# A change to a kernel

A Trainium2 kernel in Tile for eight cores. Each change is traced through the code before it is run; then its result is given, and at the end why.

## The inputs

From the reference program:

~~~python
D_MODEL = 1024
BATCH = 1
SEQ = 1024
DEPTH = 2
CHUNK = 64
N_META = 16
HEAD_DIM = 64
N_GROUPS = 4
GROUP_W = D_MODEL // N_GROUPS
MIX_W = N_GROUPS * GROUP_W
CONV_K = 3
SWA_HEADS = GROUP_W // HEAD_DIM
SWA_KV_HEADS = SWA_HEADS // 2
SWA_GQA = SWA_HEADS // SWA_KV_HEADS
SWA_WINDOW = 128
SWA_WIN_CHUNKS = SWA_WINDOW // CHUNK
ROPE_THETA = 500000.0
ROPE_DIMS = HEAD_DIM // 4
RET_HEADS = GROUP_W // HEAD_DIM
RET_THETA = 10000.0
RET_EPS = 1e-6
RWKV_HEADS = GROUP_W // HEAD_DIM
DECAY_LORA = 32
A_LORA = 32
V_LORA = 32
G_LORA = 64
RWKV_GN_EPS = 64e-5
D_FF = 256 * round(8 * D_MODEL / 3 / 256)
LN_EPS = 1e-5
ALPHA = (2 * DEPTH) ** 0.25
BETA = (8 * DEPTH) ** -0.25
CONV_P = 3 * GROUP_W
SWA_P = SWA_HEADS * HEAD_DIM + 2 * SWA_KV_HEADS * HEAD_DIM
RET_P = 4 * GROUP_W
RWKV_SIZES = (GROUP_W, GROUP_W, GROUP_W, DECAY_LORA, A_LORA, G_LORA)
RWKV_P = sum(RWKV_SIZES)
IN_SIZES = (CONV_P, SWA_P, RET_P, RWKV_P)
IN_P = sum(IN_SIZES)
~~~

The reference program's inputs, by name, type and shape, before any split over the cores:

~~~text
x: bfloat16 [1, 1024, 1024]
meta_tokens: bfloat16 [16, 1024]
ln_in_g: bfloat16 [1024]
ln_in_b: bfloat16 [1024]
w_in: bfloat16 [2, 1024, 3200]
conv_w: bfloat16 [2, 3, 256]
swa_sinks: bfloat16 [2, 4]
rwkv_mu: bfloat16 [2, 896]
rwkv_w0: bfloat16 [2, 256]
rwkv_w_up: bfloat16 [2, 32, 256]
rwkv_a0: bfloat16 [2, 256]
rwkv_a_up: bfloat16 [2, 32, 256]
rwkv_g_up: bfloat16 [2, 64, 256]
rwkv_k_k: bfloat16 [2, 256]
rwkv_k_a: bfloat16 [2, 256]
rwkv_r_k: bfloat16 [2, 4, 64]
rwkv_gn_w: bfloat16 [2, 256]
rwkv_gn_b: bfloat16 [2, 256]
rwkv_v0: bfloat16 [1, 256]
rwkv_v_down: bfloat16 [1, 256, 32]
rwkv_v_up: bfloat16 [1, 32, 256]
w_out: bfloat16 [2, 1024, 1024]
ln1_g: bfloat16 [2, 1024]
ln1_b: bfloat16 [2, 1024]
ffn_w_up: bfloat16 [2, 1024, 5632]
ffn_conv_w: bfloat16 [2, 3, 5632]
ffn_w_down: bfloat16 [2, 2816, 1024]
ln2_g: bfloat16 [2, 1024]
ln2_b: bfloat16 [2, 1024]
~~~

## The kernel

This version passes the check below. Parts that the changes do not touch are left out, as marked.

~~~python
import ml_dtypes
import numpy as np
import concourse.bass as bass
from concourse import mybir
BF = mybir.dt.bfloat16
F32 = mybir.dt.float32
AF = mybir.ActivationFunctionType
OP = mybir.AluOpType
AX = mybir.AxisListType
DBG = None
NT = 144
PF = 16
ALPHA = 4.0 ** 0.25
GROUPS = [list(range(8))]
LEVELS = (4, 8, 16, 32, 64)
NEG = -1e30
RING = 10
DECAY = -float(np.exp(-0.5)) * 0.5
def input_shard_spec():
    return {}
def _gammas():
    return 1.0 - 2.0 ** (-5.0 - np.arange(4, dtype=np.float64))
def _pack(parts):
    off, cols = {}, []
    pos = 0
    for name, a in parts:
        a = np.asarray(a, np.float32).reshape(128, -1)
        off[name] = (pos, a.shape[1])
        pos += a.shape[1]
        cols.append(a)
    return off, np.concatenate(cols, axis=1)
# ... lines 32 to 42 left out
    bo = (i // 64 == t // 64).astype(np.float32)
# ... lines 44 to 136 left out
        soff, sm = _pack([("m0", m0), ("m1", 1.0 - m0), ("rc", rc), ("bm", bm),
                          ("eps", np.full((128, 1), 1e-5)), ("epsr", np.full((128, 1), 1e-6)),
                          ("epsg", np.full((128, 1), 64e-5)),
                          ("kb", np.full((128, 1), 0.5 * np.log(65536.0) + np.log(0.5)))])
        smalls.append(sm)
    return off, np.stack(tabs), soff, np.stack(smalls)
def kernel(tc, ins, outs):
    nc = tc.nc
    V, S, G, T = nc.vector, nc.scalar, nc.gpsimd, nc.tensor
# ... lines 146 to 153 left out
    pid_v = nc.vector.partition_id()
    prev_s = (pid_s + 7) % 8
    prev_v = nc.vector.snap((pid_v + 7) % 8)
    def dep(inst, on):
        tc.add_manual_dep(inst.ins, on.ins.name, mybir.DependencyInfo(mybir.DependencyClass.Sync, mybir.DependencyReason.DATA), reason="hold")
    def after(inst, *deps):
        for d in deps:
            if d is not None:
                tc.add_manual_dep(inst.ins, d.ins.name, mybir.DependencyInfo(mybir.DependencyClass.NoSync, mybir.DependencyReason.DATA), reason="table order")
        return inst
    from contextlib import ExitStack
    with ExitStack() as es:
# ... lines 166 to 169 left out
        NB = {"bk": 3, "bs": 2, "acc": 3}
        def bank(dt=F32, tag="bk"):
            if dt == F32:
                return pp.tile([128, 512], F32, name=tag, tag=tag, bufs=NB[tag])
            return pp.tile([128, 1024], BF, name=tag + "b", tag=tag, bufs=NB[tag])
        def abank():
            return bank(F32, "acc")[:, 0:3 * NT].rearrange("p (a t) -> p a t", t=NT)
        ALIAS = {}
# ... lines 178 to 198 left out
        def at(name, shape, dt=BF, bufs=1):
            tag, bufs = ALIAS.get(name, (name, bufs))
            return ap.tile(shape, dt, name=name, tag=tag, bufs=bufs)
        def dump(name, t):
            if DBG is not None:
                DBG(nc, name, t)
        le0 = S.preload_act_table_set("natural_log_exp_and_others")
        xa_ = wp.tile([128, 4096], BF, name="wring", tag="wring", bufs=RING)
# ... lines 207 to 209 left out
        sm = cp.tile([128, stab.shape[2]], F32, name="sm")
        cbi = cp.tile([128, 128], BF, name="cbi")
        cb = cp.tile([128, ctab.shape[1] - 128], BF, name="cb")
        tb = cp.tile([128, ttab.shape[2]], BF, name="tb")
        lor = cp.tile([128, 2, 6, 128], BF, name="lor")
        vdn = cp.tile([128, 2, 32], BF, name="vdn")
        vup = cp.tile([32, 256], BF, name="vup")
        G.memset(lor[:], 0.0)
        ident = cbi[:]
        S.dma_start(out=cbi[:], in_=ctab_d[:, 0:128])
        nc.sync.dma_start(out=sm[:], in_=stab_d[bass.ds(pid_s, 1), :, :].rearrange("a p f -> p (a f)"))
        nc.sync.dma_start(out=xm[16:32, :], in_=ins["x"][0, bass.ds(prev_s * 128 + 112, 16), :])
        def C(name):
            o, n = coff[name]
            return ident if name == "ident" else cb[:, o - 128:o - 128 + n]
        def SM(name, k=0):
            o, n = soff[name]
            return sm[:, o + k:o + k + 1]
        def TB(name):
            o, n = toff[name]
            return tb[:, o:o + n]
        r128 = lambda a: a.rearrange("l (r f) -> (l r) f", f=128)
        one = lambda a: a.rearrange("(r f) -> r f", f=128)
# ... lines 233 to 241 left out
        def load_params(nm_, rows, eng):
# ... lines 243 to 251 left out
            pc = cp.tile([128, n], F32, name=f"prm{nm_}")
# ... lines 253 to 256 left out
        S.dma_start(out=xm[0:16, :], in_=ins["meta_tokens"][:, :])
        prm["A"] = load_params("A", rowsA, [nc.sync, S])
        def PR(l, nm, k=0, n=1):
            t, base, per = pinfo[nm]
            o = base + per * l + k
            return prm[t][:, o:o + n]
        wdma = []
        def wload(out_, in_):
            d = nc.sync.dma_start(out=out_, in_=in_)
            if len(wdma) >= 2:
                dep(d, wdma[-2])
            wdma.append(d)
        def chunk():
            return wp.tile([128, 4096], BF, name="wring", tag="wring", bufs=RING)
        class Cols:
            def __init__(self, src, lo, n, eng):
                self.parts = []
                for c0 in range(0, n, 512):
                    cw = min(512, n - c0)
                    v = chunk()[:, 0:8 * cw].rearrange("p (k n) -> p k n", k=8)
                    wload(v, src[:, :, lo + c0:lo + c0 + cw])
                    self.parts.append(v)
            def __call__(self, k, m):
                return self.parts[m // 4][:, k, 128 * (m % 4):128 * (m % 4) + 128]
# ... lines 281 to 312 left out
        sel = cp.tile([32, 16], BF, name="sel")
        V.tensor_scalar(sel[:], ident[0:32, 0:16], SM("m0")[0:32], None, OP.mult)
        V.scalar_tensor_tensor(sel[:], ident[0:32, 16:32], SM("m1")[0:32], sel[:], OP.mult, OP.add)
        last = None
        for src, n, c0 in ((xt, 128, PF), (xm, 32, 0)):
# ... lines 318 to 350 left out
        for l in range(2):
            d = cp.tile([128, 20], F32, name=f"drv{l}")
# ... lines 353 to 358 left out
        scan1 = cp.tile([128, 2, NT], F32, name="scan1")
# ... lines 360 to 363 left out
        for s in LEVELS:
            for p in range(2):
                Xz[s, p] = cp.tile([128, 2, 128], BF, name=f"Xz{s}{p}")
                G.memset(Xz[s, p][:], 0.0)
        gbd = cp.tile([128, 8, 2, 128], BF, name="gbd")
        G.memset(gbd[:], 0.0)
        sbd = cp.tile([128, 2, 2, 128], BF, name="sbd")
        G.memset(sbd[:], 0.0)
        vB = cp.tile([128, 128], BF, name="vB")
        G.memset(vB[:], 0.0)
        ka = cp.tile([128, 2, 256], BF, name="ka")
        G.memset(ka[:], 0.0)
        xs1 = cp.tile([128, 464], BF, name="xs1")
        G.memset(xs1[:], 0.0)
        u_ = cp.tile([128, 2, NT + 2], F32, name="cu")
# ... lines 379 to 382 left out
        fcw = cp.tile([128, 264], F32, name="fcw")
# ... lines 384 to 390 left out
        snk = cp.tile([128, 8], F32, name="snk")
        snb = at("snb", [128, 8])
        G.dma_start(out=snb[:], in_=ins["swa_sinks"][:, :].flatten().partition_broadcast(128))
        V.tensor_copy(snk[:], snb[:])
        def inproj(w, tiles, hb, tag="bk", cuts=((0, NT),)):
            b = bank(F32, tag)
            bv = b[:, 0:3 * NT].rearrange("p (a t) -> p a t", t=NT)
            for c0, c1 in cuts:
                for a, m in enumerate(tiles):
                    for k in range(8):
                        T.matmul(bv[:, a, c0:c1], w(k, m), hb[:, k, c0:c1], start=(k == 0), stop=(k == 7), skip_group_check=True)
            return bv
        def bc(x, n):
            return x.unsqueeze(1).to_broadcast([x.shape[0], n, x.shape[1]])
        def v2(b):
            return b[:, 0:2 * NT].rearrange("p (a t) -> p a t", t=NT)
        vfirst = cp.tile([128, 2, NT], F32, name="vfirst")
        def halo(h, held):
            tl = at("tl", [128, 16], BF, 1)
            V.tensor_copy(tl[:].rearrange("p (k t) -> p k t", t=2), h[:, :, NT - 2:NT])
            rv = at("rvh", [128, 8, 16], BF, 1)
            with tc.collective(replica_groups=GROUPS, shared_outs=[rv[:]], sems=1) as cc:
                (recv,) = cc.sems
                inc = cc.remote_dma_broadcast_einops(rv[:], tl[:], remote_sem=recv, repeat="R p t -> S p R t")
                cc.wait_inc(recv, inc, acquire=[rv[:]])
            t1 = at("t1h", [128, 8, 2], BF, 1)
            got = V.tensor_scalar(t1[:], rv[:, bass.ds(prev_v, 1), :].rearrange("p a (k t) -> p (a k) t", t=2), SM("m1"), None, OP.mult)
            V.scalar_tensor_tensor(h[:, :, PF - 2:PF], h[:, :, PF - 2:PF], SM("m0"), t1[:], OP.mult, OP.add)
            dep(wdma[held], got)
        def layernorm(l, nm, accs, hin, hout, pre):
            sb_ = at("lns", [128, 8, NT], BF, 2)
            sq = at("lnq", [128, 8, NT], BF, 2)
# ... lines 423 to 452 left out
            return last
        def prefix(src, name):
            t = at("px_" + name, [128, 2, PF])
            G.tensor_copy(t[:], src[:, :, 0:PF])
            return t[:].rearrange("p j t -> p (j t)")
        def meta_tok(src, tag):
            b = bank(BF, tag)
            bv = b[0:32, 0:128].rearrange("r (p f) -> r p f", p=2)
            T.transpose(b[0:32, 0:128], src, ident)
            return bv
        def main_tok(srcs, tag):
            b = bank(BF, tag)
            for a, (src, j) in enumerate(srcs):
                T.transpose(b[:, 128 * a:128 * a + 128], src[:, j, PF:NT], ident)
            return b
        HV = [slice(0, 64), slice(64, 128)]
        for l in range(2):
# ... lines 470 to 483 left out
            def tanh(*a, **k):
                tanhs.append(after(S.activation(*a, AF.Tanh, **k), tset["th"]))
# ... lines 486 to 529 left out
            P_ = at("P_", [128, 2, NT], F32)
# ... lines 531 to 537 left out
            PX = at("PX", [128, 2, NT], F32)
# ... lines 539 to 595 left out
            MS = {}
# ... lines 597 to 604 left out
            def blk(x, s, e):
                return x.rearrange("q j (b e s) -> q j b e s", e=2, s=s)[:, :, :, e, :]
# ... lines 607 to 646 left out
            eT = at("eT", [128, 2], F32)
            S.activation(eT[:], P_[:, :, NT - 1], AF.Exp)
            eM = at("eM", [128, 2], F32)
            S.activation(eM[:], P_[:, :, PF - 1], AF.Exp)
            eR = at("eR", [128, 2], F32)
            S.activation(eR[:], Pr[:], AF.Exp)
            eG = at("eG", [128, 2], F32)
            V.tensor_tensor(eG[:], eT[:], eR[:], OP.mult)
            bh = at("bh", [128, 2, NT])
            kh = at("kh", [128, 2, NT])
            for j in range(2):
                for dst, src in ((bh, bt), (kh, kt)):
                    V.tensor_scalar(dst[:, j, PF:NT], src[:, j, PF:NT], eT[:, j:j + 1], None, OP.mult)
                    G.tensor_scalar(dst[:, j, 0:PF], src[:, j, 0:PF], eM[:, j:j + 1], None, OP.mult)
            for p in range(2):
                sl = HV[p]
                b = bank(F32, "bs")
                for j in range(2):
                    T.matmul(b[:, 128 * j:128 * j + 128], kt[sl, j, PF:NT], ar[sl, j, 0, PF:NT], start=True, stop=True)
                kt_ = at(f"KT{p}", [128, 2, 2, 128])
                V.tensor_tensor(kt_[:, 0], b[:, 0:256].rearrange("q (j t) -> q j t", j=2), bc(C("m2")[:, 0:128], 2), OP.mult)
                KT.append(kt_)
            VT = at("VT", [128, 2, 128])
            KH = at("KH", [128, 2, 128])
            BH = at("BH", [128, 2, 128])
            R_ = at("R_", [128, 2, 2, 128])
            b = main_tok([(vb, 0), (vb, 1), (ar[:, :, 0, :], 0), (ar[:, :, 0, :], 1)], "bs")
            S.activation(VT[:].rearrange("p j f -> p (j f)"), b[:, 0:256], AF.Identity)
            S.activation(R_[:, :, :, 0:64].rearrange("q p j f -> q j p f"), b[:, 256:512].rearrange("q (j p f) -> q j p f", j=2, p=2), AF.Identity)
            b = bank(F32, "bs")
            bv = b[:, 0:256].rearrange("q (p j f) -> q p j f", p=2, j=2)
            for p in range(2):
                for j in range(2):
                    T.matmul(bv[:, p, j, :], KT[p][:, 0, j, :], VT[:, j, HV[p]], start=True, stop=True)
            S.activation(R_[:, :, :, 64:128], bv, AF.Identity)
            b = main_tok([(bh, 0), (bh, 1), (kh, 0), (kh, 1)], "bs")
            S.activation(BH[:].rearrange("p j f -> p (j f)"), b[:, 0:256], AF.Identity)
            S.activation(KH[:].rearrange("p j f -> p (j f)"), b[:, 256:512], AF.Identity)
            btm, ktm = prefix(bt, "bt"), prefix(kt, "kt")
            arm = at("px_ar", [128, 2, 2, PF])
            G.tensor_copy(arm[:, 0], ar[:, :, 0, 0:PF])
            G.tensor_tensor(arm[:, 1], rr[:, :, 0:PF], e3[:, :, 0:PF], OP.mult)
            armv = arm[:].rearrange("q a j t -> q a (j t)")
# ... lines 690 to 692 left out
            AM = at("AM", [32, 2, 4, 32])
            for p in range(2):
                sl = HV[p]
                b = bank(F32, "bs")
                bv = b[0:32, 0:160].rearrange("p (a t) -> p a t", a=5)
# ... lines 698 to 700 left out
                V.tensor_tensor(M4[:, p], bv[:, 0:2, :], n4m, OP.mult)
                V.tensor_tensor(AM[:, p], bv[:, 1:5, :], m5[:, 1:5, :], OP.mult)
            MB = at("MB", [32, 2, 2, 32])
            G.tensor_tensor(MB[:].rearrange("q p a t -> q (p a) t"), M4[:].rearrange("q p a t -> q (p a) t"), bc(ident[0:32, 0:32], 4), OP.add)
# ... lines 705 to 714 left out
            MA = at("MA", [32, 2, 2, 32])
# ... lines 716 to 721 left out
            MT = at("MT", [32, 2, 2, 32], BF, 2)
            for a in range(2):
                V.tensor_tensor(MT[:, :, a], bv[:, :, a], MB[:, :, 1 - a], OP.add)
            for si in range(2):
# ... lines 726 to 729 left out
                XM = at("XM", [32, 2, 32], BF, 2)
                S.activation(XM[:], xv, AF.Identity)
                b2 = bank(F32, "bs")
                bv = b2[0:32, 0:128].rearrange("q (p a t) -> q p a t", p=2, a=2)
                for p in range(2):
                    T.matmul(bv[:, p, 0, :], XM[:, p, :], MT[:, p, 0, :], start=True, stop=True)
# ... lines 736 to 738 left out
                MT = MT2
            VM = at("VM", [32, 2, 64])
            KM = at("KM", [32, 2, 2, 64])
            BM = at("BM", [32, 2, 2, 64])
            S.activation(VM[:], meta_tok(prefix(vb, "vb"), "bs"), AF.Identity)
            for dst, src in ((KM, kh), (BM, bh)):
                mtk = meta_tok(prefix(src, "kh" if src is kh else "bh"), "bs")
                for j in range(2):
                    S.activation(dst[:, :, j, :], mtk, AF.Identity, scale=SM("bm", j)[0:32])
            RM = at("RM", [32, 2, 64])
            b = bank(F32, "bs")
            bvm = b[0:32, 0:128].rearrange("q (p f) -> q p f", p=2)
            for p in range(2):
                T.matmul(bvm[:, p, :], AM[:, p, 2, :], VM[:, p, :], start=True, stop=True)
            S.activation(RM[:], bvm, AF.Identity)
            UM = at("UM", [32, 2, 64])
            b = bank(F32, "bs")
            bvm = b[0:32, 0:128].rearrange("q (p f) -> q p f", p=2)
            for p in range(2):
                T.matmul(bvm[:, p, :], MT[:, p, 0, :], RM[:, p, :], start=True, stop=True)
            S.activation(UM[:], bvm, AF.Identity)
            bm_ = bank(F32, "bs")
            hm = bm_[:, 0:128].rearrange("q (j f) -> q j f", j=2)
            for p in range(2):
                sl = HV[p]
                for j in range(2):
                    T.matmul(hm[sl, j, :], KM[:, p, j, :], VM[:, p, :], start=True, stop=False, skip_group_check=True)
                    T.matmul(hm[sl, j, :], BM[:, p, j, :], UM[:, p, :], start=False, stop=True, skip_group_check=True)
            S.activation(xs2[:, 2], hm, AF.Identity)
            qs = at("qs", [128, 3, NT])
            vs_ = at("vs_", [128, NT])
            qk = at("qk", [128, 4, NT])
            vt_ = at("vt_", [128, 2, NT])
            gc = at("gc", [128, 2, NT], F32)
            cbx = at("cbx", [128, 6, NT])
            def evac(dst, src, **k):
                with tc.high_priority():
                    S.activation(dst, src, AF.Identity, **k)
# ... lines 777 to 790 left out
            Z_ = at("Z_", [128, 2, 2, 128])
# ... lines 792 to 850 left out
            VR = at("VR", [128, 2, 128])
            KR = at("KR", [128, 2, 128])
# ... lines 853 to 855 left out
            VRM = at("VRM", [32, 2, 64])
            S.activation(VRM[:], meta_tok(prefix(vt_, "vt"), "acc"), AF.Identity)
            KRM = at("KRM", [32, 2, 2, 64])
# ... lines 859 to 873 left out
            with tc.collective(replica_groups=GROUPS, shared_outs=[xr1[:], xr2[:]], sems=2) as cc:
                r2, r1 = cc.sems
                inc2 = cc.remote_dma_broadcast_einops(xr2[:], xs2[:].rearrange("p a j f -> p (a j f)"), remote_sem=r2, repeat="R p t -> S p R t")
                inc1 = cc.remote_dma_broadcast_einops(xr1[:], xs1[:], remote_sem=r1, repeat="R p t -> S p R t")
                cc.wait_inc(r2, inc2, acquire=[xr2[:]])
                cc.wait_inc(r1, inc1, acquire=[xr1[:]])
            S.activation(gg[:], v2(lg), AF.Identity)
            V.tensor_tensor(ar[:, :, 1, PF:NT], rr[:, :, PF:NT], e3[:, :, PF:NT], OP.mult)
# ... lines 882 to 896 left out
            QT = at("QT", [128, 2, 128])
# ... lines 898 to 917 left out
            qh2 = at("qh2", [128, 2, NT])
            G.tensor_tensor(qh2[:], qr_, C("qdec").rearrange("p (j t) -> p j t", j=2), OP.mult)
            rmk = C("retmask").rearrange("q (p x) -> q p x", p=2)
            sT = []
            for p in range(2):
                sl = HV[p]
                b = bank(F32, "acc")
                for j in range(2):
                    T.matmul(b[:, 128 * j:128 * j + 128], kr_[sl, j, PF:NT], qr_[sl, j, PF:NT], start=True, stop=True)
                s_ = at(f"sT{p}", [128, 2, 128])
                V.tensor_tensor(s_[:].rearrange("q j t -> q (j t)"), b[:, 0:256], rmk[:, p, :], OP.mult)
                sT.append(s_)
            krp, qrp = prefix(kr_, "kr"), prefix(qr_, "qr")
            sTm = at("sTm", [32, 2, 32])
            rmm = C("retmm").rearrange("q (p t) -> q p t", p=2)[0:32]
            for p in range(2):
                sl = HV[p]
                b = bank(F32, "acc")
                T.matmul(b[0:32, 0:32], krp[sl, :], qrp[sl, :], start=True, stop=True)
                V.tensor_tensor(sTm[:, p, :], b[0:32, 0:32], rmm[:, p, :], OP.mult)
            G.tensor_tensor(u_[:, :, 2:NT + 2], cbx[:, 2:4, :], cbx[:, 4:6, :], OP.mult)
            cv = at("cv", [128, 3, 2, NT])
            for q in range(3):
                for j in range(2):
                    S.activation(cv[:, q, j, :], u_[:, j, q:NT + q], AF.Identity, scale=PR(l, "conv", 2 * q + j))
            G.tensor_tensor(cv[:, 0], cv[:, 0], cv[:, 1], OP.add)
            G.tensor_tensor(cv[:, 0], cv[:, 0], cv[:, 2], OP.add)
            G.tensor_tensor(ym[:, 0:2, :], cbx[:, 0:2, :], cv[:, 0], OP.mult)
            accs = [abank() for _ in range(3)]
            def outproj(ks, first=False, final=False):
                for b_ in range(3):
                    for k in ks:
                        for o in range(3 * b_, min(8, 3 * b_ + 3)):
                            T.matmul(accs[b_][:, o % 3, :], w["o"](k, o), ym[:, k, :], start=(first and k == ks[0] and o % 3 == 0), stop=(final and k == ks[-1]), skip_group_check=True)
            outproj((0, 1), first=True)
            xv2 = xr2[:].rearrange("p r (a j f) -> p r a j f", a=3, j=2)
            for c0, c1 in ((0, 2), (2, 7)):
                got = V.tensor_copy(gbd[HV[0], c0:c1, :, HV[0]], xv2[HV[0], c0:c1, 0])
                if c0 == 0:
                    dep(wdma[w["if"] + (2 if l == 0 else 2)], got)
                S.activation(gbd[HV[1], c0:c1, :, HV[1]], xv2[HV[1], c0:c1, 0], AF.Identity)
            Sc = at("Sc", [128, 8, 2, 64])
            V.tensor_copy(Sc[:, 0], xv2[:, 0, 2])
            for c in range(7):
                if c % 4 == 0:
                    b = bank()
                bv = b[:, 128 * (c % 4):128 * (c % 4) + 128].rearrange("q (j f) -> q j f", j=2)
                for j in range(2):
                    lc = T.matmul(bv[:, j, :], gbd[:, c, j, :], Sc[:, c, j, :], start=True, stop=True)
                V.tensor_tensor(Sc[:, c + 1], bv, xv2[:, c, 1], OP.add)
            for p in range(2):
                sl = HV[p]
                V.tensor_copy(sbd[sl, 0, :, sl], Sc[sl, bass.ds(pid_v, 1), :, :].rearrange("q a j f -> q (a j) f"))
            def headnorm(main, meta, eps, name, gate, tag):
                yb = at(name + "yb", [128, 2, NT])
                S.activation(yb[:, :, PF:NT], main, AF.Identity)
                V.tensor_copy(yb[:, :, 0:PF], meta)
                yc = yb[:]
                if name == "rw":
                    b1 = bank(F32, tag)
                    for j in range(2):
                        T.matmul(v2(b1)[:, j, :], C("cent"), yb[:, j, :], start=True, stop=True)
                    yc = v2(b1)
                y2 = at(name + "y2", [128, 2, NT])
                S.activation(y2[:], yc, AF.Square)
                yq = at(name + "yq", [128, 2, NT])
                V.tensor_tensor(yq[:], yc, gate[:], OP.mult)
                b2 = bank(F32, tag)
                for j in range(2):
                    T.matmul(v2(b2)[:, j, :], C("bmean"), y2[:, j, :], start=True, stop=True)
                var = at(name + "var", [128, 2, NT], F32)
                after(S.activation(var[:], v2(b2), AF.Ln, bias=eps), le)
                rs = at(name + "rs", [128, 2, NT])
                last = S.activation(rs[:], var[:], AF.Exp, scale=-0.5)
                return yq, rs, last
            by = bank()
            bym = by[:, 256:288]
            yv = by[:, 0:256].rearrange("q (j t) -> q j t", j=2)
            yvm = bym[:, 0:32].rearrange("q (j t) -> q j t", j=2)
            for p in range(2):
                sl = HV[p]
                T.matmul(bym[sl, 0:32], VM[:, p, :], AM[:, p, 3, :], start=True, stop=False)
                T.matmul(bym[sl, 0:32], UM[:, p, :], AM[:, p, 1, :], start=False, stop=True)
            for j in range(2):
                T.matmul(yv[:, j, :], sbd[:, 0, j, :], QT[:, j, :], start=True, stop=False, skip_group_check=True)
                for p in range(2):
                    sl = HV[p]
                    T.matmul(yv[sl, j, :], VT[:, j, sl], KT[p][:, 1, j, :], start=False, stop=False, skip_group_check=True)
                    T.matmul(yv[sl, j, :], Z_[:, p, j, 64:128], AT[p][:, 1, j, :], start=False, stop=True, skip_group_check=True)
            yq, rs, ex1 = headnorm(yv, yvm, SM("epsg"), "rw", gq, "bk")
            V.tensor_tensor(yq[:], yq[:], rs[:], OP.mult)
            V.tensor_tensor(ym[:, 6:8, :], yq[:], bon[:], OP.add)
            qo = at("qo", [128, 128])
            b = bank(F32, "bs")
            T.matmul(b[:, 0:128], C("swap"), qs[:, 2, PF:NT], start=True, stop=True)
            G.tensor_copy(ka[:, 0, 128:256], qs[:, 2, PF:NT])
            S.activation(ka[:, 1, 128:256], b[:, 0:128], AF.Identity)
            V.tensor_copy(ka[:, 0, 64:128], xr1[:, bass.ds(prev_v, 1), 256:320].rearrange("p a t -> p (a t)"))
            V.tensor_copy(ka[:, 0, 0:16], xr1[:, 0, 320:336])
            V.tensor_copy(vB[64:128, :], xr1[64:128, bass.ds(prev_v, 1), 336:464].rearrange("p a t -> p (a t)"))
            V.tensor_copy(vB[0:16, :], xr1[0:16, 0, 336:464])
            b = bank(F32, "bs")
            T.matmul(b[:, 0:128], C("swap"), ka[:, 0, 0:128], start=True, stop=True)
            S.activation(ka[:, 1, 0:128], b[:, 0:128], AF.Identity)
            sink = snk[:, 4 * l:4 * l + 4].rearrange("q (j p) -> q p j", j=2)
            pe = at("sxpe", [128, 2, 2, 256])
            scm = at("scm", [16, 2, 2, 16], F32)
            def softmax(s, n, name, pe, p):
                mx = at(f"{name}mx{p}", [128, 2], F32)[0:n]
                V.tensor_reduce(mx, s, AX.X, OP.max)
                V.tensor_tensor(mx, mx, sink[0:n, p], OP.max)
                nm = at(f"{name}nm{p}", [128, 2], F32)[0:n]
                V.tensor_scalar(nm, mx, -1.0, None, OP.mult)
                es_ = at(f"{name}es{p}", [128, 2], F32)[0:n]
                V.tensor_tensor(es_, sink[0:n, p], mx, OP.subtract)
                l1 = after(S.activation(es_, es_, AF.Exp), le)
                su = at(f"{name}su{p}", [128, 2], F32)[0:n]
                for j in range(2):
                    l1 = after(S.activation(pe[:, j, :], s[:, j, :], AF.Exp, bias=nm[:, j:j + 1], accum_out=su[:, j:j + 1]), le)
                V.tensor_tensor(su, su, es_, OP.add)
                V.reciprocal(su, su)
                for j in range(2):
                    V.tensor_scalar(pe[:, j, :], pe[:, j, :], su[:, j:j + 1], None, OP.mult)
                return l1
            exs = []
            pem = at("smpe", [16, 2, 2, 16])
            for p in range(2):
                sl = HV[p]
                b = bank(F32, "bs")
                bv = b[:].rearrange("q (j k) -> q j k", j=2)
                for j in range(2):
                    src = ka[:, 0 if p == j else 1, :]
                    T.matmul(bv[:, j, :], ident, TB("mask"), start=True, stop=False)
                    T.matmul(bv[:, j, :], qs[sl, j, PF:NT], src[sl, :], start=False, stop=True)
                exs.append(softmax(bv, 128, "sx", pe[:, p], p))
            for p in range(2):
                sl = HV[p]
                b = bank(F32, "bs")
                for j in range(2):
                    src = ka[:, 0 if p == j else 1, :]
                    T.matmul(b[0:16, 16 * j:16 * j + 16], qs[sl, j, 0:PF], src[sl, 0:16], start=True, stop=True)
                exs.append(softmax(b[0:16, 0:32].rearrange("q (j k) -> q j k", j=2), 16, "sm", pem[:, p], p))
            PT = at("PT", [128, 2, 2, 2, 128])
            for hf in range(2):
                b = bank(BF, "bs")
                for p in range(2):
                    for j in range(2):
                        T.transpose(b[:, 256 * p + 128 * j:256 * p + 128 * j + 128], pe[:, p, j, 128 * hf:128 * hf + 128], ident)
                if hf == 0:
                    V.tensor_copy(PT[:, hf].rearrange("q p j t -> q (p j t)"), b[:, 0:512])
                else:
                    S.activation(PT[:, hf].rearrange("q p j t -> q (p j t)"), b[:, 0:512], AF.Identity)
            b = bank(BF, "bs")
            for p in range(2):
                for j in range(2):
                    T.transpose(b[0:16, 32 * p + 16 * j:32 * p + 16 * j + 16], pem[:, p, j, :], ident[0:16, 0:16])
            PTm = at("PTm", [16, 2, 2, 16])
            V.tensor_copy(PTm[:].rearrange("q p j t -> q (p j t)"), b[0:16, 0:64])
            bo = bank(F32, "bs")
            for p in range(2):
                sl = HV[p]
                for j in range(2):
                    js = slice(64 * j, 64 * j + 64)
                    T.matmul(bo[sl, 128 * j:128 * j + 128], vB[:, js], PT[:, 0, p, j, :], start=True, stop=False, skip_group_check=True)
                    T.matmul(bo[sl, 128 * j:128 * j + 128], vO[:, js], PT[:, 1, p, j, :], start=False, stop=True, skip_group_check=True)
            bom = bo[:, 256:288]
            for p in range(2):
                sl = HV[p]
                for j in range(2):
                    js = slice(64 * j, 64 * j + 64)
                    T.matmul(bom[sl, 16 * j:16 * j + 16], vMt[:, js], PTm[:, p, j, :], start=True, stop=True)
            S.activation(ym[:, 2:4, PF:NT], bo[:, 0:256].rearrange("q (j t) -> q j t", j=2), AF.Identity)
            S.activation(ym[:, 2:4, 0:PF], bom[:, 0:32].rearrange("q (j t) -> q j t", j=2), AF.Identity)
            outproj((2, 3))
            rc = soff["rc"][0]
            rx = xr1[:, :, 0:256].rearrange("p r (a j f) -> p r a j f", a=2, j=2)
            Sr = at("Sr", [128, 2, 8, 64], F32)
            rcv = sm[:, rc:rc + 18].rearrange("q (j s) -> q j s", j=2)
            for j in range(2):
                G.tensor_tensor(Sr[:, j, 0:7], rx[:, 0:7, 0, j, :], rcv[:, j, 0:7].unsqueeze(2).to_broadcast([128, 7, 64]), OP.mult)
            G.tensor_tensor(Sr[:, :, 7], rx[:, 0, 1], rcv[:, :, 8].unsqueeze(2).to_broadcast([128, 2, 64]), OP.mult)
            for n_ in (4, 2, 1):
                G.tensor_tensor(Sr[:, :, 0:n_], Sr[:, :, 0:n_], Sr[:, :, n_:2 * n_], OP.add)
            for p in range(2):
                sl = HV[p]
                G.tensor_copy(sbd[sl, 1, :, sl], Sr[sl, :, 0])
            bo = bank(F32, "bs")
            bom = bo[:, 256:288]
            ov = bo[:, 0:256].rearrange("q (j t) -> q j t", j=2)
            ovm = bom[:, 0:32].rearrange("q (j t) -> q j t", j=2)
            for p in range(2):
                T.matmul(bom[HV[p], 0:32], VRM[:, p, :], sTm[:, p, :], start=True, stop=True)
            for j in range(2):
                after(T.matmul(ov[:, j, :], sbd[:, 1, j, :], qh2[:, j, PF:NT], start=True, stop=False, skip_group_check=True), lc)
                for p in range(2):
                    sl = HV[p]
                    T.matmul(ov[sl, j, :], VR[:, j, sl], sT[p][:, j, :], start=False, stop=True, skip_group_check=True)
            yq, rs, ex2 = headnorm(ov, ovm, SM("epsr"), "rt", gr, "bs")
            V.tensor_tensor(ym[:, 4:6, :], yq[:], rs[:], OP.mult)
            outproj((4, 5))
            outproj((6, 7), final=True)
            dump(f"ym{l}", ym)
            h1 = at("h1", [128, 8, NT], BF, 1)
            lx = layernorm(l, "ln1", accs, hb, h1, le)
            si_set = after(S.preload_act_table_set("silu_and_others"), lx, ex1, ex2, *exs)
            halo(h1, w["if"] + 11)
            dump(f"h1{l}", h1)
            accs = [abank() for _ in range(3)]
            silus = []
            for i in range(11):
                for q in range(2):
                    m = 2 * i + q
                    b = bank(F32, "bs" if m % 5 in (1, 3) else "bk")
                    bv = v2(b)
                    for c0, c1 in (((PF, NT), (0, PF)) if m < 3 else ((0, NT),)):
                        for hf in range(2):
                            for k in range(8):
                                T.matmul(bv[:, hf, c0:c1], w["u"][i][:, k, hf, 128 * q:128 * q + 128], h1[:, k, c0:c1], start=(k == 0), stop=(k == 7), skip_group_check=True)
                    cz = at("cz", [128, 2, NT], F32, 3)
                    for hf in range(2):
                        c_ = 132 * l + 22 * hf + m
                        S.activation(cz[:, hf, :], bv[:, hf, :], AF.Identity, scale=fcw[:, 88 + c_:89 + c_])
                        V.scalar_tensor_tensor(cz[:, hf, 1:NT], bv[:, hf, 0:NT - 1], fcw[:, 44 + c_:45 + c_], cz[:, hf, 1:NT], OP.mult, OP.add)
                        V.scalar_tensor_tensor(cz[:, hf, 2:NT], bv[:, hf, 0:NT - 2], fcw[:, c_:c_ + 1], cz[:, hf, 2:NT], OP.mult, OP.add)
# ... lines 1142 to 1169 left out
~~~

## The check

Each version is built for the chip and then run in the instruction-level simulator with its race detector on. The run must end, and the outputs must be finite and agree with the reference within bounds. A version can fail by a data race, a semaphore race, a deadlock, NaN or inf, wrong values, a read of memory that it has not written, or a refusal by the build. The simulator fills memory that was never written with NaN and refuses most reads of bytes that still belong to an earlier tile. Tile gives a tile its slot at its first write; tiles of one tag take their slots in the order in which the code first writes them, while other ready work may be reordered; a deadlock over slots is found when the kernel is built. The race detector takes semaphore waits and drains, with what follows from them, as order. Queue order serves between TensorE's matmuls and transposes, except in the row-tile case below; on another engine it does not order a compute instruction's write after an earlier compute instruction's read, whatever the distance. It also counts as data races, when nothing orders them, two engines on one PSUM bank and 32-partition quadrant, reads included; two matmuls from different row tiles of one tiling mode into one bank and quadrant; and two Pool instructions in which different Q7 cores both read or both write the same 16 partitions, the cores being counted from each operand's start partition. A wait on an engine's compute instruction covers its earlier compute instructions. Most reads of SBUF or PSUM bytes last written under another tensor's name are refused, padding included.

## Change 1, to the kernel above

~~~diff
--- before.py
+++ after.py
@@ -670,9 +670,12 @@
             KH = at("KH", [128, 2, 128])
             BH = at("BH", [128, 2, 128])
             R_ = at("R_", [128, 2, 2, 128])
-            b = main_tok([(vb, 0), (vb, 1), (ar[:, :, 0, :], 0), (ar[:, :, 0, :], 1)], "bs")
+            b = bank(F32, "bs")
+            for j in range(2):
+                T.matmul(b[:, 128 * j:128 * j + 128], vb[:, j, PF:NT], C("cent"), start=True, stop=True)
             S.activation(VT[:].rearrange("p j f -> p (j f)"), b[:, 0:256], AF.Identity)
-            S.activation(R_[:, :, :, 0:64].rearrange("q p j f -> q j p f"), b[:, 256:512].rearrange("q (j p f) -> q j p f", j=2, p=2), AF.Identity)
+            b = main_tok([(ar[:, :, 0, :], 0), (ar[:, :, 0, :], 1)], "bs")
+            S.activation(R_[:, :, :, 0:64].rearrange("q p j f -> q j p f"), b[:, 0:256].rearrange("q (j p f) -> q j p f", j=2, p=2), AF.Identity)
             b = bank(F32, "bs")
             bv = b[:, 0:256].rearrange("q (p j f) -> q p j f", p=2, j=2)
             for p in range(2):
@@ -740,7 +743,9 @@
             VM = at("VM", [32, 2, 64])
             KM = at("KM", [32, 2, 2, 64])
             BM = at("BM", [32, 2, 2, 64])
-            S.activation(VM[:], meta_tok(prefix(vb, "vb"), "bs"), AF.Identity)
+            b = bank(F32, "bs")
+            T.matmul(b[0:32, 0:128], prefix(vb, "vb"), C("cent"), start=True, stop=True)
+            S.activation(VM[:].rearrange("r p f -> r (p f)"), b[0:32, 0:128], AF.Identity)
             for dst, src in ((KM, kh), (BM, bh)):
                 mtk = meta_tok(prefix(src, "kh" if src is kh else "bh"), "bs")
                 for j in range(2):
@@ -943,85 +948,13 @@
             G.tensor_tensor(cv[:, 0], cv[:, 0], cv[:, 1], OP.add)
             G.tensor_tensor(cv[:, 0], cv[:, 0], cv[:, 2], OP.add)
             G.tensor_tensor(ym[:, 0:2, :], cbx[:, 0:2, :], cv[:, 0], OP.mult)
-            accs = [abank() for _ in range(3)]
-            def outproj(ks, first=False, final=False):
-                for b_ in range(3):
-                    for k in ks:
-                        for o in range(3 * b_, min(8, 3 * b_ + 3)):
-                            T.matmul(accs[b_][:, o % 3, :], w["o"](k, o), ym[:, k, :], start=(first and k == ks[0] and o % 3 == 0), stop=(final and k == ks[-1]), skip_group_check=True)
-            outproj((0, 1), first=True)
-            xv2 = xr2[:].rearrange("p r (a j f) -> p r a j f", a=3, j=2)
-            for c0, c1 in ((0, 2), (2, 7)):
-                got = V.tensor_copy(gbd[HV[0], c0:c1, :, HV[0]], xv2[HV[0], c0:c1, 0])
-                if c0 == 0:
-                    dep(wdma[w["if"] + (2 if l == 0 else 2)], got)
-                S.activation(gbd[HV[1], c0:c1, :, HV[1]], xv2[HV[1], c0:c1, 0], AF.Identity)
-            Sc = at("Sc", [128, 8, 2, 64])
-            V.tensor_copy(Sc[:, 0], xv2[:, 0, 2])
-            for c in range(7):
-                if c % 4 == 0:
-                    b = bank()
-                bv = b[:, 128 * (c % 4):128 * (c % 4) + 128].rearrange("q (j f) -> q j f", j=2)
-                for j in range(2):
-                    lc = T.matmul(bv[:, j, :], gbd[:, c, j, :], Sc[:, c, j, :], start=True, stop=True)
-                V.tensor_tensor(Sc[:, c + 1], bv, xv2[:, c, 1], OP.add)
-            for p in range(2):
-                sl = HV[p]
-                V.tensor_copy(sbd[sl, 0, :, sl], Sc[sl, bass.ds(pid_v, 1), :, :].rearrange("q a j f -> q (a j) f"))
-            def headnorm(main, meta, eps, name, gate, tag):
-                yb = at(name + "yb", [128, 2, NT])
-                S.activation(yb[:, :, PF:NT], main, AF.Identity)
-                V.tensor_copy(yb[:, :, 0:PF], meta)
-                yc = yb[:]
-                if name == "rw":
-                    b1 = bank(F32, tag)
-                    for j in range(2):
-                        T.matmul(v2(b1)[:, j, :], C("cent"), yb[:, j, :], start=True, stop=True)
-                    yc = v2(b1)
-                y2 = at(name + "y2", [128, 2, NT])
-                S.activation(y2[:], yc, AF.Square)
-                yq = at(name + "yq", [128, 2, NT])
-                V.tensor_tensor(yq[:], yc, gate[:], OP.mult)
-                b2 = bank(F32, tag)
-                for j in range(2):
-                    T.matmul(v2(b2)[:, j, :], C("bmean"), y2[:, j, :], start=True, stop=True)
-                var = at(name + "var", [128, 2, NT], F32)
-                after(S.activation(var[:], v2(b2), AF.Ln, bias=eps), le)
-                rs = at(name + "rs", [128, 2, NT])
-                last = S.activation(rs[:], var[:], AF.Exp, scale=-0.5)
-                return yq, rs, last
-            by = bank()
-            bym = by[:, 256:288]
-            yv = by[:, 0:256].rearrange("q (j t) -> q j t", j=2)
-            yvm = bym[:, 0:32].rearrange("q (j t) -> q j t", j=2)
-            for p in range(2):
-                sl = HV[p]
-                T.matmul(bym[sl, 0:32], VM[:, p, :], AM[:, p, 3, :], start=True, stop=False)
-                T.matmul(bym[sl, 0:32], UM[:, p, :], AM[:, p, 1, :], start=False, stop=True)
-            for j in range(2):
-                T.matmul(yv[:, j, :], sbd[:, 0, j, :], QT[:, j, :], start=True, stop=False, skip_group_check=True)
-                for p in range(2):
-                    sl = HV[p]
-                    T.matmul(yv[sl, j, :], VT[:, j, sl], KT[p][:, 1, j, :], start=False, stop=False, skip_group_check=True)
-                    T.matmul(yv[sl, j, :], Z_[:, p, j, 64:128], AT[p][:, 1, j, :], start=False, stop=True, skip_group_check=True)
-            yq, rs, ex1 = headnorm(yv, yvm, SM("epsg"), "rw", gq, "bk")
-            V.tensor_tensor(yq[:], yq[:], rs[:], OP.mult)
-            V.tensor_tensor(ym[:, 6:8, :], yq[:], bon[:], OP.add)
-            qo = at("qo", [128, 128])
-            b = bank(F32, "bs")
-            T.matmul(b[:, 0:128], C("swap"), qs[:, 2, PF:NT], start=True, stop=True)
+            b = bank(F32, "acc")
+            T.matmul(b[:, 0:NT], C("swap"), qs[:, 2, :], start=True, stop=True)
             G.tensor_copy(ka[:, 0, 128:256], qs[:, 2, PF:NT])
-            S.activation(ka[:, 1, 128:256], b[:, 0:128], AF.Identity)
-            V.tensor_copy(ka[:, 0, 64:128], xr1[:, bass.ds(prev_v, 1), 256:320].rearrange("p a t -> p (a t)"))
-            V.tensor_copy(ka[:, 0, 0:16], xr1[:, 0, 320:336])
-            V.tensor_copy(vB[64:128, :], xr1[64:128, bass.ds(prev_v, 1), 336:464].rearrange("p a t -> p (a t)"))
-            V.tensor_copy(vB[0:16, :], xr1[0:16, 0, 336:464])
-            b = bank(F32, "bs")
-            T.matmul(b[:, 0:128], C("swap"), ka[:, 0, 0:128], start=True, stop=True)
-            S.activation(ka[:, 1, 0:128], b[:, 0:128], AF.Identity)
+            S.activation(ka[:, 1, 128:256], b[:, PF:NT], AF.Identity)
+            ksw = at("ksw", [128, PF])
+            V.tensor_copy(ksw[:], b[:, 0:PF])
             sink = snk[:, 4 * l:4 * l + 4].rearrange("q (j p) -> q p j", j=2)
-            pe = at("sxpe", [128, 2, 2, 256])
-            scm = at("scm", [16, 2, 2, 16], F32)
             def softmax(s, n, name, pe, p):
                 mx = at(f"{name}mx{p}", [128, 2], F32)[0:n]
                 V.tensor_reduce(mx, s, AX.X, OP.max)
@@ -1039,8 +972,96 @@
                 for j in range(2):
                     V.tensor_scalar(pe[:, j, :], pe[:, j, :], su[:, j:j + 1], None, OP.mult)
                 return l1
-            exs = []
-            pem = at("smpe", [16, 2, 2, 16])
+            b = bank(F32, "acc")
+            for p in range(2):
+                sl = HV[p]
+                for j in range(2):
+                    T.matmul(b[0:16, 32 * p + 16 * j:32 * p + 16 * j + 16], qs[sl, j, 0:PF], (qs[sl, 2, 0:PF] if p == j else ksw[sl, :]), start=True, stop=True)
+            sm4 = b[0:16, 0:64].rearrange("q (a k) -> q a k", k=16)
+            sk4 = sink[0:16].rearrange("q p j -> q p j")
+            mm = at("smm", [16, 2, 2], F32)
+            mmf = mm[:].rearrange("q p j -> q (p j)")
+            V.tensor_reduce(mmf, sm4, AX.X, OP.max)
+            V.tensor_tensor(mm[:], mm[:], sk4, OP.max)
+            sd = at("smd", [16, 4, 17], F32)
+            V.tensor_tensor(sd[:, :, 0:16], sm4, mmf.unsqueeze(2).to_broadcast([16, 4, 16]), OP.subtract)
+            V.tensor_tensor(sd[:, :, 16].rearrange("q (p j) -> q p j", p=2), sk4, mm[:], OP.subtract)
+            exs = [after(S.activation(sd[:], sd[:], AF.Exp), le)]
+            V.tensor_reduce(mmf, sd[:], AX.X, OP.add)
+            V.reciprocal(mmf, mmf)
+            pem = at("smpe", [16, 4, 16])
+            V.tensor_tensor(pem[:], sd[:, :, 0:16], mmf.unsqueeze(2).to_broadcast([16, 4, 16]), OP.mult)
+            b = bank(BF, "acc")
+            for a in range(4):
+                T.transpose(b[0:16, 16 * a:16 * a + 16], pem[:, a, :], ident[0:16, 0:16])
+            PTm = at("PTm", [16, 2, 2, 16])
+            V.tensor_copy(PTm[:].rearrange("q p j t -> q (p j t)"), b[0:16, 0:64])
+            b = bank(F32, "acc")
+            for p in range(2):
+                for j in range(2):
+                    T.matmul(b[HV[p], 16 * j:16 * j + 16], vMt[:, 64 * j:64 * j + 64], PTm[:, p, j, :], start=True, stop=True)
+            S.activation(ym[:, 2:4, 0:PF], b[:, 0:32].rearrange("q (j t) -> q j t", j=2), AF.Identity)
+            accs = [abank() for _ in range(3)]
+            def outproj(ks, first=False, final=False):
+                for b_ in range(3):
+                    for k in ks:
+                        for o in range(3 * b_, min(8, 3 * b_ + 3)):
+                            T.matmul(accs[b_][:, o % 3, :], w["o"](k, o), ym[:, k, :], start=(first and k == ks[0] and o % 3 == 0), stop=(final and k == ks[-1]), skip_group_check=True)
+            outproj((0, 1), first=True)
+            def headnorm(y, eps, name, gate):
+                y2 = at(name + "y2", [128, 2, NT])
+                S.activation(y2[:], y, AF.Square)
+                yq = at(name + "yq", [128, 2, NT])
+                V.tensor_tensor(yq[:], y, gate[:], OP.mult)
+                b2 = bank()
+                for j in range(2):
+                    T.matmul(v2(b2)[:, j, :], C("bmean"), y2[:, j, :], start=True, stop=True)
+                var = at(name + "var", [128, 2, NT], F32)
+                after(S.activation(var[:], v2(b2), AF.Ln, bias=eps), le)
+                rs = at(name + "rs", [128, 2, NT])
+                last = S.activation(rs[:], var[:], AF.Exp, scale=-0.5)
+                return yq, rs, last
+            by = bank()
+            yv = v2(by)
+            for p in range(2):
+                sl = HV[p]
+                T.matmul(yv[sl, :, 0:PF], VM[:, p, :], AM[:, p, 3, :], start=True, stop=False, skip_group_check=True)
+                T.matmul(yv[sl, :, 0:PF], UM[:, p, :], AM[:, p, 1, :], start=False, stop=False, skip_group_check=True)
+                for j in range(2):
+                    T.matmul(yv[sl, j, PF:NT], VT[:, j, sl], KT[p][:, 1, j, :], start=False, stop=False, skip_group_check=True)
+                    T.matmul(yv[sl, j, PF:NT], Z_[:, p, j, 64:128], AT[p][:, 1, j, :], start=False, stop=False, skip_group_check=True)
+            xv2 = xr2[:].rearrange("p r (a j f) -> p r a j f", a=3, j=2)
+            with tc.high_priority():
+                for c0, c1 in ((0, 2), (2, 7)):
+                    got = V.tensor_copy(gbd[HV[0], c0:c1, :, HV[0]], xv2[HV[0], c0:c1, 0])
+                    if c0 == 0:
+                        dep(wdma[w["if"] + (2 if l == 0 else 2)], got)
+                    S.activation(gbd[HV[1], c0:c1, :, HV[1]], xv2[HV[1], c0:c1, 0], AF.Identity)
+                Sc = at("Sc", [128, 8, 2, 64])
+                V.tensor_copy(Sc[:, 0], xv2[:, 0, 2])
+                b = bank()
+                for c in range(7):
+                    bv = b[:, 128 * (c % 4):128 * (c % 4) + 128].rearrange("q (j f) -> q j f", j=2)
+                    for j in range(2):
+                        lc = T.matmul(bv[:, j, :], gbd[:, c, j, :], Sc[:, c, j, :], start=True, stop=True)
+                    V.tensor_tensor(Sc[:, c + 1], bv, xv2[:, c, 1], OP.add)
+                for p in range(2):
+                    sl = HV[p]
+                    V.tensor_copy(sbd[sl, 0, :, sl], Sc[sl, bass.ds(pid_v, 1), :, :].rearrange("q a j f -> q (a j) f"))
+            with tc.high_priority():
+                for j in range(2):
+                    T.matmul(yv[:, j, PF:NT], sbd[:, 0, j, :], QT[:, j, :], start=False, stop=(j == 1), skip_group_check=True)
+                yq, rs, ex1 = headnorm(yv, SM("epsg"), "rw", gq)
+                V.tensor_tensor(yq[:], yq[:], rs[:], OP.mult)
+                V.tensor_tensor(ym[:, 6:8, :], yq[:], bon[:], OP.add)
+            V.tensor_copy(ka[:, 0, 64:128], xr1[:, bass.ds(prev_v, 1), 256:320].rearrange("p a t -> p (a t)"))
+            V.tensor_copy(ka[:, 0, 0:16], xr1[:, 0, 320:336])
+            V.tensor_copy(vB[64:128, :], xr1[64:128, bass.ds(prev_v, 1), 336:464].rearrange("p a t -> p (a t)"))
+            V.tensor_copy(vB[0:16, :], xr1[0:16, 0, 336:464])
+            b = bank(F32, "bs")
+            T.matmul(b[:, 0:128], C("swap"), ka[:, 0, 0:128], start=True, stop=True)
+            S.activation(ka[:, 1, 0:128], b[:, 0:128], AF.Identity)
+            pe = at("sxpe", [128, 2, 2, 256])
             for p in range(2):
                 sl = HV[p]
                 b = bank(F32, "bs")
@@ -1050,13 +1071,6 @@
                     T.matmul(bv[:, j, :], ident, TB("mask"), start=True, stop=False)
                     T.matmul(bv[:, j, :], qs[sl, j, PF:NT], src[sl, :], start=False, stop=True)
                 exs.append(softmax(bv, 128, "sx", pe[:, p], p))
-            for p in range(2):
-                sl = HV[p]
-                b = bank(F32, "bs")
-                for j in range(2):
-                    src = ka[:, 0 if p == j else 1, :]
-                    T.matmul(b[0:16, 16 * j:16 * j + 16], qs[sl, j, 0:PF], src[sl, 0:16], start=True, stop=True)
-                exs.append(softmax(b[0:16, 0:32].rearrange("q (j k) -> q j k", j=2), 16, "sm", pem[:, p], p))
             PT = at("PT", [128, 2, 2, 2, 128])
             for hf in range(2):
                 b = bank(BF, "bs")
@@ -1067,12 +1081,6 @@
                     V.tensor_copy(PT[:, hf].rearrange("q p j t -> q (p j t)"), b[:, 0:512])
                 else:
                     S.activation(PT[:, hf].rearrange("q p j t -> q (p j t)"), b[:, 0:512], AF.Identity)
-            b = bank(BF, "bs")
-            for p in range(2):
-                for j in range(2):
-                    T.transpose(b[0:16, 32 * p + 16 * j:32 * p + 16 * j + 16], pem[:, p, j, :], ident[0:16, 0:16])
-            PTm = at("PTm", [16, 2, 2, 16])
-            V.tensor_copy(PTm[:].rearrange("q p j t -> q (p j t)"), b[0:16, 0:64])
             bo = bank(F32, "bs")
             for p in range(2):
                 sl = HV[p]
@@ -1080,14 +1088,7 @@
                     js = slice(64 * j, 64 * j + 64)
                     T.matmul(bo[sl, 128 * j:128 * j + 128], vB[:, js], PT[:, 0, p, j, :], start=True, stop=False, skip_group_check=True)
                     T.matmul(bo[sl, 128 * j:128 * j + 128], vO[:, js], PT[:, 1, p, j, :], start=False, stop=True, skip_group_check=True)
-            bom = bo[:, 256:288]
-            for p in range(2):
-                sl = HV[p]
-                for j in range(2):
-                    js = slice(64 * j, 64 * j + 64)
-                    T.matmul(bom[sl, 16 * j:16 * j + 16], vMt[:, js], PTm[:, p, j, :], start=True, stop=True)
             S.activation(ym[:, 2:4, PF:NT], bo[:, 0:256].rearrange("q (j t) -> q j t", j=2), AF.Identity)
-            S.activation(ym[:, 2:4, 0:PF], bom[:, 0:32].rearrange("q (j t) -> q j t", j=2), AF.Identity)
             outproj((2, 3))
             rc = soff["rc"][0]
             rx = xr1[:, :, 0:256].rearrange("p r (a j f) -> p r a j f", a=2, j=2)
@@ -1101,18 +1102,16 @@
             for p in range(2):
                 sl = HV[p]
                 G.tensor_copy(sbd[sl, 1, :, sl], Sr[sl, :, 0])
-            bo = bank(F32, "bs")
-            bom = bo[:, 256:288]
-            ov = bo[:, 0:256].rearrange("q (j t) -> q j t", j=2)
-            ovm = bom[:, 0:32].rearrange("q (j t) -> q j t", j=2)
-            for p in range(2):
-                T.matmul(bom[HV[p], 0:32], VRM[:, p, :], sTm[:, p, :], start=True, stop=True)
-            for j in range(2):
-                after(T.matmul(ov[:, j, :], sbd[:, 1, j, :], qh2[:, j, PF:NT], start=True, stop=False, skip_group_check=True), lc)
-                for p in range(2):
-                    sl = HV[p]
-                    T.matmul(ov[sl, j, :], VR[:, j, sl], sT[p][:, j, :], start=False, stop=True, skip_group_check=True)
-            yq, rs, ex2 = headnorm(ov, ovm, SM("epsr"), "rt", gr, "bs")
+            br_ = bank()
+            ov = v2(br_)
+            for p in range(2):
+                sl = HV[p]
+                T.matmul(ov[sl, :, 0:PF], VRM[:, p, :], sTm[:, p, :], start=True, stop=False, skip_group_check=True)
+                for j in range(2):
+                    T.matmul(ov[sl, j, PF:NT], VR[:, j, sl], sT[p][:, j, :], start=False, stop=False, skip_group_check=True)
+            for j in range(2):
+                after(T.matmul(ov[:, j, PF:NT], sbd[:, 1, j, :], qh2[:, j, PF:NT], start=False, stop=(j == 1), skip_group_check=True), lc)
+            yq, rs, ex2 = headnorm(ov, SM("epsr"), "rt", gr)
             V.tensor_tensor(ym[:, 4:6, :], yq[:], rs[:], OP.mult)
             outproj((4, 5))
             outproj((6, 7), final=True)
~~~

### Trace

1. Hunks in order.
 (a) `VT`: two transposes become `T.matmul(b[:, 128 * j:128 * j + 128], vb[:, j, PF:NT], C("cent"), ...)` into an F32 "bs" bank. `R_` columns 0:64 now come from a two-source `main_tok` in a second "bs" bank.
 (b) `VM`: the transpose becomes a matmul of `prefix(vb, "vb")` with `C("cent")`, "bs" bank.
 (c) The swap of `qs[:, 2, :]` widens to NT columns in an "acc" bank; new tile `ksw` [128, 16].
 (d) Prefix attention moves ahead of `accs`. Four score blocks go into one "acc" bank; new tiles `smm`, `sd`, and `pem` is now [16,4,16]; then a transpose bank and an output bank, both "acc".
 (e) `headnorm` loses `yb` and its centring matmul, and always takes "bk" banks.
 (f) `by` becomes one accumulation over `v2(by)`; the scan uses one bank for seven trips; two high-priority blocks.
 (g) The retention output moves from "bs" to `br_ = bank()`, also as one accumulation. The old prefix attention is removed.

2. Hunk (a). The product is `vb[:, j, PF:NT].T @ cent`: 128 tokens by 128 features, centred. Does centring here equal centring at the end? The value axis passes linearly through `VT`, `R_[..., 64:128]`, `UM`, `hm` and the state columns, and `yv` is linear in all of them. `b[:, 0:256]` for `R_` reads sources 0 and 1 of the new call, formerly 2 and 3. `cent` was already the stationary operand of the removed centring matmul. The contents of `cent` are set in omitted lines; on a symmetric per-head centring the orientation does not matter.

3. Hunk (b). `prefix` gives [128, 32], so the output is [32, 128], and `VM` viewed as "r (p f)" has that shape. The copy is a plain one, as before. Closed.

4. Hunk (c). `b[:, 0:NT]` is 144 fp32, inside the bank. ScalarE reads PF:NT and VectorE reads 0:PF of the same bank; Tile serializes two engines on one bank. `ksw` is wholly written before the score matmuls read it. Prefix keys are now local instead of `xr1[:, 0, 320:336]`. On core 0 these should be the same keys, though the write into `xs1` is omitted. Elsewhere `halo` replaces the last two prefix columns by way of `m0` and `m1`.

5. Hunk (d), scores. The lines are `b = bank(F32, "acc")`, then for p, for j, `T.matmul(b[0:16, 32 * p + 16 * j:32 * p + 16 * j + 16], qs[sl, j, 0:PF], ...)`. Question: which row tiles and quadrants are used? `HV` is 0:64 and 64:128.
 Trip (0,0): contraction on partitions 0..63, output partitions 0..15, columns 0:16.
 Trip (0,1): partitions 0..63, columns 16:32, moving operand `ksw`.
 Trip (1,0): partitions 64..127, columns 32:48, moving operand `ksw`.
 Trip (1,1): partitions 64..127, columns 48:64.
 All four write quadrant 0 of one bank. Stationary shapes are alike (64 rows, 16 columns), so it is one tiling mode with row tiles at 0 and 64.

6. Is there a wait between trips (0,1) and (1,0)? `ksw` is awaited once, at trip (0,1); trip (1,0) reads the same finished tile. `qs` was complete when the swap matmul and the first trip read it. The only consumer of the bank, `V.tensor_reduce(mmf, sm4, ...)`, follows all four. Nothing makes TensorE wait on its own earlier matmul. The removed block had `b = bank(F32, "bs")` inside `for p`, so each row tile had its own bank; the same holds for `sT`, `sTm` and the kept 128-query scores.

7. Does queue order save it? The Trainium skill's page "PSUM — Partial Sum Buffer" says different row tiles may not access the same bank at the same time, that software must synchronise them, and that two such writes into one bank and quadrant raise the collision error. Its page "TensorE: Matmul & The Clock Gate" says matmuls on different row groups run concurrently, starting about 4 ns apart. Disjoint columns therefore do not help, and Tile gives two TensorE instructions only queue order. This pair is an unordered conflict.

8. Remaining prefix softmax. Block index `a = 2p + j` agrees with "q (p j)" in `mmf`, `pem` and `PTm`. `sd` columns 0:16 and 16 are all written before the Exp. Each VectorE instruction has at most one PSUM tensor input. The output matmuls contract from partition 0 for both p, so no second row tile appears. `vMt` is written in omitted lines.

9. "acc" slots: swap, scores, transpose and output banks in turn, then three `accs`. Each of the four is drained without need of `accs`, so three slots suffice.

10. Hunk (f), bits in `by`. For p = 0, `start=True` clears quadrants 0 and 1 over the bank; p = 1 clears quadrants 2 and 3. The `VT` matmuls find clear bits in columns PF:NT and overwrite; the `Z_` and `sbd` matmuls then add. The prefix columns receive VM then UM. Contractions here are 32 rows from partition 0, or 128 rows, so there are not two row tiles of one mode. The output view [64, 2, 16] against a flat 32-column moving operand has equal counts; whether the builder compares ranks is not shown.

11. Scan on one bank: trip 0 writes columns 0:128 and VectorE makes `Sc[:, 1]`; trip 4 reuses 0:128 but reads `Sc[:, 4]`, produced after trip 0's read. Trip 6 uses columns 256:384. Serial throughout. "bk" slots: `by`, scan and `b2` are three; `br_` follows once the scan bank is drained. No cycle is visible.

12. Hunk (g) repeats step 10's shape with VRM (32 rows) and VR (128 rows): a clear per half, then accumulation. The removed `yb` and `bom` leave no reader behind.

13. Weighing. The algebra, slots and accumulation bits hold on the visible lines. The prefix scores put row tiles 0 and 64 into one bank and quadrant in adjacent TensorE instructions with no wait between them, on every core and in both layers. The flat-against-split matmul shape is a lesser doubt, as a build refusal. The forecast is a data race reported at the prefix score matmuls.

Verdict before the run: it fails with a data race (chance of passing: 6 in 100).

### Result

The version failed with a data race.

~~~text
concourse.bass_interp.WorkerRaceCondition: Worker process crashed during simulation: 1 (exit code 1), 2 (exit code 1), 4 (exit code 1)
Worker 1 raised bass_rust.PsumBankConflict: PSUM bank conflict (core 0): PE WRITE(acc_1322) and the earlier PE WRITE(acc_1322) both use PSUM bank 7, partitions 0-31, and nothing orders them: the earlier instruction is PE instruction #1040 and engine PE is only synchronized with PE instructions through #1036. PSUM collision: two Tensor Engine matmuls from different row tiles (stationary operands at SBUF partitions 0 and 64, tiling mode 64x32) write the same PSUM bank quadrant (partitions 0-15 and 0-15) without ordering. The PE array runs different row tiles of one tiling mode concurrently; on t [cut]
Prior Instruction I-1324 :  PE Matmult wait:S[DVE_88]>=125 out=[dt.float32@acc_1322_set+16:[[512, 16], [1, 16]]] in=[dt.bfloat16@ksw_1320_set:[[16, 64], [1, 16]], dt.bfloat16@qs_968_set+144:[[432, 64], [1, 16]]] start_tensor_calc=True stop_tensor_calc=True tile_size=(64, 32) tile_position=(0, 0) ldweights=False  layer=timed_kernel
Current Instruction I-1325 :  PE Matmult out=[dt.float32@acc_1322_set+32:[[512, 16], [1, 16]]] in=[dt.bfloat16@ksw_1320_set+1024:[[16, 64], [1, 16]], dt.bfloat16@qs_968_set+27648:[[432, 64], [1, 16]]] start_tensor_calc=True stop_tensor_calc=True tile_size=(64, 32) tile_position=(64, 0) ldweights=False  layer=timed_kernel
Prior Instruction Traceback:
File "kernel.py", line 979, in kernel
T.matmul(b[0:16, 32 * p + 16 * j:32 * p + 16 * j + 16], qs[sl, j, 0:PF], (qs[sl, 2, 0:PF] if p == j else ksw[sl, :]), start=True, stop=True)
Current Instruction Traceback:
File "kernel.py", line 979, in
~~~

## Trying a fix

Steps 5 to 7 already found this: I-1324 is trip (0,1) at partition 0, I-1325 trip (1,0) at partition 64, both on acc_1322, quadrant 0; PE waits reach #1036, not #1040. The repair gives each `p` its own bank; VectorE then reads both.

~~~diff
--- before.py
+++ after.py
@@ -973,17 +973,20 @@
                     V.tensor_scalar(pe[:, j, :], pe[:, j, :], su[:, j:j + 1], None, OP.mult)
                 return l1
-            b = bank(F32, "acc")
-            for p in range(2):
-                sl = HV[p]
-                for j in range(2):
-                    T.matmul(b[0:16, 32 * p + 16 * j:32 * p + 16 * j + 16], qs[sl, j, 0:PF], (qs[sl, 2, 0:PF] if p == j else ksw[sl, :]), start=True, stop=True)
-            sm4 = b[0:16, 0:64].rearrange("q (a k) -> q a k", k=16)
+            sm2 = []
+            for p in range(2):
+                sl = HV[p]
+                b = bank(F32, "acc")
+                for j in range(2):
+                    T.matmul(b[0:16, 16 * j:16 * j + 16], qs[sl, j, 0:PF], (qs[sl, 2, 0:PF] if p == j else ksw[sl, :]), start=True, stop=True)
+                sm2.append(b[0:16, 0:32].rearrange("q (j k) -> q j k", k=16))
             sk4 = sink[0:16].rearrange("q p j -> q p j")
             mm = at("smm", [16, 2, 2], F32)
             mmf = mm[:].rearrange("q p j -> q (p j)")
-            V.tensor_reduce(mmf, sm4, AX.X, OP.max)
+            for p in range(2):
+                V.tensor_reduce(mm[:, p], sm2[p], AX.X, OP.max)
             V.tensor_tensor(mm[:], mm[:], sk4, OP.max)
             sd = at("smd", [16, 4, 17], F32)
-            V.tensor_tensor(sd[:, :, 0:16], sm4, mmf.unsqueeze(2).to_broadcast([16, 4, 16]), OP.subtract)
+            for p in range(2):
+                V.tensor_tensor(sd[:, 2 * p:2 * p + 2, 0:16], sm2[p], mm[:, p].unsqueeze(2).to_broadcast([16, 2, 16]), OP.subtract)
             V.tensor_tensor(sd[:, :, 16].rearrange("q (p j) -> q p j", p=2), sk4, mm[:], OP.subtract)
             exs = [after(S.activation(sd[:], sd[:], AF.Exp), le)]
~~~

The two row tiles now write two live tiles, hence two banks. Swap, two score, transpose and output banks pass through three "acc" slots; at most two score banks are live while the transpose takes the third, and none needs `accs`. Block order `2p + j` stays. The failing version got through the build, so the flat-against-split shape is settled. What remains is a value error or conflict behind the first stop, chiefly in early centring or the merged accumulations; a pass is likelier. Chance of passing: 80 in 100.

The patched version passed the check.

The pass confirms that a bank for each `p` removes the conflict, though it does not order the pair, and that slots and values hold in the simulator; the patched version was not run on a chip. It cures the fault and keeps the change's aim, giving up only the shared score bank and the single maximum and subtraction over four blocks. "while the transpose takes the third" is false: the transposes read `pem`, made after both score banks were read. No hunk was tested alone.

## Why change 1 failed

The deciding rule stands in the check's text and on the Trainium skill's PSUM page: queue order serves TensorE writes except across row tiles of one tiling mode that write one bank and quadrant. The removed block had `b = bank(F32, "bs")` inside `for p`, a bank for each row tile.

A chip would be harmed: the skill page measures error 1004 at four or more fp32 columns per matmul, and these write 16. This pair on a chip: not run.

The trace in hindsight. The forecast was right, and steps 5 to 7 decided it. One detail of step 6 is false: `V.tensor_reduce` is not the only consumer of the score bank, since the subtraction into `sd[:, :, 0:16]` reads `sm4` too; both follow all four matmuls, so the forecast does not change. Step 10's doubt about the 32-column operand against the [64, 2, 16] output is settled: the failing version was built, and the patched version keeps those lines. That build also shows no deadlock over the slots of steps 9 and 11, and the pass settles the accumulation questions of steps 10 to 12 for the simulator. Steps 2, 4 and 8 lean on left-out lines for `cent`, `Z_`, `xs1` and `vMt`, and they say so except for `Z_`.

To carry over. When matmuls from separate banks are merged into one, compare the start partitions of their stationary operands: different row tiles of one tiling mode, here slices at 0 and 64, must not write one bank and quadrant without a wait or an explicit drain between them, even on disjoint columns. A bank for each row tile is one way to avoid it.
